# A change to a kernel

A Trainium2 kernel in raw Bass. Each change is traced through the code before it is run; then its result is given, and at the end why.

## The inputs

From the reference program:

~~~python
D_MODEL = 1024
BATCH = 1
SEQ = 1024
DEPTH = 1
DEC_BATCH = 8
DEC_SEQ = 4
PAST_LEN = 4096
PAGE_SIZE = 128
MLA_HEADS = 16
QK_NOPE = 64
QK_ROPE = 32
V_HEAD = 64
Q_LORA = 384
KV_LORA = 256
ROPE_THETA = 10000.0
Q_BLOCK = 128
ATTN_SCALE = (QK_NOPE + QK_ROPE) ** -0.5
SSM_EXPAND = 2
D_INNER = SSM_EXPAND * D_MODEL
SSM_HEADDIM = 64
SSM_HEADS = D_INNER // SSM_HEADDIM
SSM_GROUPS = 4
SSM_STATE = 128
CONV_WIDTH = 4
CONV_DIM = D_INNER + 2 * SSM_GROUPS * SSM_STATE
SSD_CHUNK = 256
D_FF = ((8 * D_MODEL // 3 + 255) // 256) * 256
ALPHA = (2.0 * DEPTH) ** 0.25
BETA = (8.0 * DEPTH) ** -0.25
IN_SPLITS = (Q_LORA, KV_LORA, QK_ROPE, D_INNER, CONV_DIM, SSM_HEADS, 2 * D_MODEL)
IN_OFFSETS = tuple(sum(IN_SPLITS[:i + 1]) for i in range(len(IN_SPLITS) - 1))
D_IN_PROJ = sum(IN_SPLITS)
kernel_name = "hybrid_mla_ssd_gated_deepnorm_step"
~~~

The reference program's inputs, by name, type and shape:

~~~text
x_prompt: float32 [1, 1024, 1024]
x_sample: float32 [8, 4, 1024]
cache_ckv: float32 [1, 320, 128, 256]
cache_kpe: float32 [1, 320, 128, 32]
state_ssm: float32 [1, 8, 32, 64, 128]
state_conv: float32 [1, 8, 3, 3072]
page_table: int32 [8, 32]
w_in: float32 [1, 1024, 7872]
b_gate: float32 [1, 2048]
q_norm_g: float32 [1, 384]
kv_norm_g: float32 [1, 256]
w_uq: float32 [1, 384, 1536]
w_ukv: float32 [1, 256, 2048]
conv_w: float32 [1, 4, 3072]
conv_b: float32 [1, 3072]
dt_bias: float32 [1, 32]
a_log: float32 [1, 32]
d_skip: float32 [1, 32]
ssm_norm_g: float32 [1, 2048]
w_branch_a: float32 [1, 1024, 1024]
w_branch_b: float32 [1, 2048, 1024]
w_out: float32 [1, 1024, 1024]
ln1_g: float32 [1, 1024]
ln1_b: float32 [1, 1024]
w_ffn_gate: float32 [1, 1024, 2816]
w_ffn_up: float32 [1, 1024, 2816]
w_ffn_down: float32 [1, 2816, 1024]
ln2_g: float32 [1, 1024]
ln2_b: float32 [1, 1024]
~~~

## The kernel

This version passes the check below. Parts that the changes do not touch are left out, as marked.

~~~python
from contextlib import ExitStack, contextmanager
import math
import numpy as np
import concourse.bass as bass
from concourse import mybir
F32 = mybir.dt.float32
F32R = mybir.dt.float32r
BF16 = mybir.dt.bfloat16
I32 = mybir.dt.int32
ALU = mybir.AluOpType
ACT = mybir.ActivationFunctionType
AX = mybir.AxisListType.X
P = 128
# ... lines 14 to 17 left out
HEADS, NOPE, ROPE, VH = 16, 64, 32, 64
QH = NOPE + ROPE
QL, KL = 384, 256
PAGE, PAST = 128, 4096
NPG = PAST // PAGE
# ... lines 23 to 28 left out
C_Q, C_KV, C_PE = 0, QL, QL + KL
# ... lines 30 to 37 left out
        self.sem, self.n, self.loops = sem, 0, []
    def value(self, back=0):
        v = self.n - back
        for reg, per, _ in self.loops:
# ... lines 42 to 46 left out
    def next(self, by=1):
        self.n += by
        return self.value()
# ... lines 50 to 65 left out
    wrong = {t.sem.name: t.n - begun[t] for t, p in per.items() if t.n - begun[t] != p}
# ... lines 67 to 74 left out
def constants():
    half = ROPE // 2
# ... lines 77 to 81 left out
    rope[1, QH:QH + half], rope[1, QH + half:P] = -np.sin(ang), np.sin(ang)
    c = {"ident": np.eye(P), "ones": np.ones((P, P))}
    at = np.arange(P)
    c["causal"] = (at[:, None] <= at[None, :]) * 1.0
    s = np.arange(NS)
    same = (s[:, None] // NT == s[None, :] // NT)
# ... lines 88 to 105 left out
    where, at = {}, 0
# ... lines 107 to 110 left out
OUTS = {"y_prompt": (1, SEQ, D_MODEL), "y_sample": (NB, NT, D_MODEL), "ckv_prompt": (1, 1, SEQ, KL),
        "kpe_prompt": (1, 1, SEQ, ROPE), "ssm_prompt": (1, 1, SH, SP_, SN), "conv_prompt": (1, 1, CW - 1, CONV),
        "ckv_sample": (1, NB, NT, KL), "kpe_sample": (1, NB, NT, ROPE), "ssm_sample": (1, NB, SH, SP_, SN),
        "conv_sample": (1, NB, CW - 1, CONV)}
def build(nc, a, o, stop=99, debug=None):
# ... lines 116 to 131 left out
    def sem(name):
        if name in taken:
            return sem(taken[name][0])
        if name not in sems:
            sems[name] = nc.alloc_semaphore(name)
        return sems[name]
# ... lines 138 to 149 left out
        if debug is not None and name in debug:
# ... lines 151 to 176 left out
        at, n = where[name]
# ... lines 178 to 180 left out
    ps = nc.alloc_psum_tensor("ps", [P, 8, 512], F32)
# ... lines 182 to 192 left out
    d_kvs = scratch("d_kvs", [KL, NS])
# ... lines 194 to 216 left out
    tokst = [sq[:, b, 0:KL + ROPE] for b in range(2)]
# ... lines 218 to 297 left out
    HT = HEADS * NT
    kvb = [ar("kvb0", [P, NPG, KL]), None]
# ... lines 300 to 303 left out
    kvt = ar("kvt", [P, 2, NPG, P])
    kpt = ar("kpt", [P, NPG // 4, P])
# ... lines 306 to 308 left out
    kts = ar("kts", [P, KL])
    pgi, pgf = ar("pgi", [P, NB], I32), ar("pgf", [P, 2, NB])
    pgx = ar("pgx", [P, 2, NB], mybir.dt.uint32)
    qcur = [ar(f"qcur{b}", [P, 6, HT]) for b in range(2)]
# ... lines 313 to 316 left out
    kvb[1], kpb[1] = ar("kvb1", [P, NPG, KL]), ar("kpb1", [P, NPG, ROPE])
    NBK = NPG // 2
    prb, prt = ar("prb", [P, NBK + 1, P]), ar("prt", [P, NBK + 1, P])
    oseq = ar("oseq", [P, NB, KL])
    ar = Arena(at_kvt)
    ukt = ar("ukt", [NOPE, HEADS, KL])
# ... lines 323 to 370 left out
    def _(sp):
# ... lines 372 to 393 left out
        for name, at, n in (("b_gate", V_GATE, 16), ("q_norm_g", V_QN, 3), ("kv_norm_g", V_KVN, 2),
                            ("ssm_norm_g", V_SSM, 16), ("ln1_g", V_L1G, 8), ("ln1_b", V_L1B, 8),
                            ("ln2_g", V_L2G, 8), ("ln2_b", V_L2B, 8)):
# ... lines 397 to 413 left out
        for j, (r0, r1) in enumerate(((R0, R1), (R1, R2))):
# ... lines 415 to 444 left out
        def step(g, c):
            _, _, l, n = step_of(g, c)
            at = slice(c * P, c * P + n)
# ... lines 448 to 510 left out
        one = lambda d, h: d[bass.ds(h, 1)].rearrange("a p n -> (a p) n")
# ... lines 512 to 543 left out
        def row_units(w, row, rows_, cols):
            return [[(columns(cols), w[bass.ds(row, rows_), c:c + cols].rearrange("(k p) n -> p k n", p=P))]
# ... lines 546 to 561 left out
        def y_and_z(g):
            for j in range(4):
                at = slice((g * 4 + j) * P, (g * 4 + j + 1) * P)
# ... lines 565 to 570 left out
        def features(d, row, units, att_g=None):
# ... lines 572 to 596 left out
    def _(pool):
# ... lines 598 to 620 left out
        def split_queries(u, s):
# ... lines 622 to 625 left out
            parts = ((slice(0, QH), slice(0, QH)), (slice(QH, QH + 16), slice(NOPE + 16, QH)), (slice(QH + 16, P), slice(NOPE, NOPE + 16)))
# ... lines 627 to 683 left out
        def cached(b, h, q):
            for dst, src in ((kvb[b], a["cache_ckv"][0]), (kpb[b], a["cache_kpe"][0])):
                pool.indirect_dma_start(
                    out=dst[:, h * NBK:(h + 1) * NBK, :].rearrange("p r c -> p (r c)"), out_offset=None,
# ... lines 688 to 714 left out
    def _(pe):
# ... lines 716 to 732 left out
        def products(b, hi, lo, xh, xl, kt, chunks, m=P, ready=None):
            n = 3 * kt
            for i in range(n):
# ... lines 736 to 739 left out
                for c, (at, width) in enumerate(chunks):
# ... lines 741 to 759 left out
        def sum_rows(i):
            b = bank_set(1)
            pe.wait_ge(sem("sq_ready"), k["sq_ready"].next())
            for c, (at, width) in enumerate(all_tokens):
# ... lines 764 to 773 left out
        def key_tile(i):
# ... lines 775 to 782 left out
            last = pe.transpose(ps[0:n, 6 + i % 2, KL:KL + ROPE], small[R0:R1, i * P:i * P + n], ident[R0:R1, R0:R1])
            last.then_inc(sem("keys_turned"), k["keys_turned"].adds(1))
        def keys_and_values(s):
            pe.wait_ge(sem("unit_split"), k["unit_split"].next())
            hi, lo = whi[s % 2], wlo[s % 2]
            for half in range(2):
                b = bank_set(1)
                view = lambda t: lambda j: t[:, j * 512 + half * P:j * 512 + (half + 1) * P]
                last = products(b, view(hi), view(lo), kn_hi, kn_lo, 2, [(0, 512), (512, 512)])
                last.then_inc(sem("sub_done"), k["sub_done"].adds(1))
                for t in range(4 * half, 4 * half + 4):
# ... lines 794 to 843 left out
        last = pe.matmul(ps[0:NS, 6, 256:288], const("same_s")[0:NS], da[0:NS, 8], start=True, stop=True)
# ... lines 845 to 852 left out
        last = pe.matmul(ps[0:SH, 7, 0:NS], da[0:NS, 8, :], const("causal_s")[0:NS], start=True, stop=True)
# ... lines 854 to 895 left out
        def ssm_main(g, c):
# ... lines 897 to 906 left out
            if c:
                pe.wait_ge(sem("ec_ready"), k["ec_ready"].next())
                for h in range(HG):
                    last = pe.matmul(out(h), state[:, h], s_e[b][:, h], start=h < 2, stop=False, skip_group_check=True)
                last.then_inc(sem("state_read"), k["state_read"].adds(1))
            pe.wait_ge(sem("g_ready"), k["g_ready"].next())
            for h in range(HG):
                last = pe.matmul(out(h), s_xd[b][:, h], s_g[b][:, h], start=c == 0 and h < 2, stop=h >= HG - 2, skip_group_check=True)
# ... lines 915 to 920 left out
        def ssm_samples(g):
# ... lines 922 to 928 left out
            for h in range(HG):
                r = 64 * (h % 2)
                pe.matmul(ps[r:r + 64, YB, h // 2 * NS:(h // 2 + 1) * NS], s_xd[b][0:NS, h], s_g[b][0:NS, h, 0:NS],
                          start=h < 2, stop=False, skip_group_check=True)
# ... lines 933 to 935 left out
            for q in range(NB):
# ... lines 937 to 939 left out
                for h in range(HG):
                    r = 64 * (h % 2)
                    col = h // 2 * NS + q * NT
                    last = pe.matmul(ps[r:r + 64, YB, col:col + NT], s_it[:, h // 2, r:r + 64], s_e[b][:, h, q * NT:(q + 1) * NT],
                                     start=False, stop=h == HG - 1, skip_group_check=True)
# ... lines 945 to 989 left out
        def scores(pp, G, i):
# ... lines 991 to 1000 left out
            last = pe.matmul(ps[:, first_bank + at // 512, at % 512:at % 512 + P], ident_b[:, :], after_b[:, :], start=False, stop=True,
                             skip_group_check=True)
# ... lines 1003 to 1007 left out
            for h in range(2):
                pe.wait_ge(sem(f"pt_read{h}"), k[f"pt_read{h}"].held())
                for c in range(c0, 4):
                    last = pe.transpose(ps[:, 4 + h, c * P:(c + 1) * P], pr[G][2 * (3 - c) + h][:, kb_ * P:(kb_ + 1) * P], ident)
                last.then_inc(sem(f"t_ready{h}"), k[f"t_ready{h}"].adds(1))
        def weigh(pp, G, kb_):
            c0 = max(kb_ - 4 * G, 0)
            first = kb_ == 4 * G + 3
            if first:
                pe.wait_ge(sem(f"o_read{G}"), k[f"o_read{G}"].held())
            for h in range(2):
                last = pe.matmul(ps[64 * h:64 * h + 64, 6 + G, c0 * P:512], vb[pp][h][:, kb_, :], ptb[kb_ % 2][h][:, c0 * P:512],
                                 start=first, stop=kb_ == 0, skip_group_check=True)
            if kb_ == 0:
                last.then_inc(sem("o_ready"), k["o_ready"].adds(1))
        def later_rows(pp, final=False):
            for i in range(8):
                scores(pp, 1, i)
                if i % 2 == 0:
                    turn_probs(0, 3 - i // 2)
                    if i:
                        weigh(pp, 0, 4 - i // 2)
                    elif not final:
                        weigh(1 - pp, 1, 0)
        def earlier_rows(pp, more=True):
            for i in range(8):
                if more:
                    scores(1 - pp, 0, i)
                turn_probs(1, 7 - i)
                if i:
                    weigh(pp, 1, 8 - i)
                else:
                    weigh(pp, 0, 0)
        per_two = {k["s_ready"]: 32, k["n_ready"]: 32, k["o_ready"]: 4} | pairs(k, {"head_full": 96, "s_read": 16, "pt_read": 24,
                   "t_ready": 24, "o_read": 2})
        for i in range(8):
            scores(0, 0, i)
        pe.wait_ge(sem("bt_read"), k["bt_read"].next())
        pe.wait_ge(sem("cb_read"), k["cb_read"].next())
        pe.wait_ge(sem("y_out"), k["y_out"].next())
        pe.wait_ge(sem("new_out"), k["new_out"].next())
        later_rows(0, True)
        with looped(pe, HEADS // 4 - 1, per_two):
            earlier_rows(0)
            later_rows(1)
            earlier_rows(1)
            later_rows(0)
        earlier_rows(0)
        later_rows(1)
        earlier_rows(1, False)
        for h in range(2):
            pe.wait_ge(sem(f"pt_read{h}"), k[f"pt_read{h}"].same())
        weigh(1, 1, 0)
        if stop < 6:
            return
        pe.wait_ge(sem("late_full"), k["late_full"].next(96))
        for b in range(2):
            pe.wait_ge(sem(f"s_read{b}"), k[f"s_read{b}"].same())
            pe.wait_ge(sem(f"pt_read{b}"), k[f"pt_read{b}"].same())
            pe.wait_ge(sem(f"o_read{b}"), k[f"o_read{b}"].same())
        for h in range(HEADS):
            for j in range(2):
                last = pe.transpose(ps[0:NOPE, h // 2, (h % 2 * 2 + j) * P:(h % 2 * 2 + j + 1) * P],
                                    wkv[:, j, h * P:h * P + NOPE], ident)
            if h % 2:
                last.then_inc(sem("uk_turned"), k["uk_turned"].adds(1))
        pe.wait_ge(sem("uk_ready"), k["uk_ready"].next(8))
        for j in range(2):
            for h in range(HEADS):
                last = pe.matmul(ps[:, j, h * NS:(h + 1) * NS], ukt[:, h, j * P:(j + 1) * P], qs[:, h, :], start=True, stop=True)
        last.then_inc(sem("lat_ready"), k["lat_ready"].adds(1))
        def turn_keys(b, i, first=False):
            if i < 2 or i == 2 + NBK // 2 * 2:
                h = 0 if i == 0 else 1
                if i < 2:
                    pe.wait_ge(sem(f"kv_full{b}{h}"), k[f"kv_full{b}{h}"].next(32))
            if not first or i >= 3:
                pe.wait_ge(sem(f"keys_read{(i + 1) % 2}"), k[f"keys_read{(i + 1) % 2}"].next())
            for r in range(4):
                if i < 2:
                    src = kpb[b][:, 16 * i + 4 * r:16 * i + 4 * r + 4, :].rearrange("p r c -> p (r c)")
                else:
                    g, j = divmod(i - 2, 2)
                    src = kvb[b][:, 4 * g + r, j * P:(j + 1) * P]
                last = pe.transpose(ps[:, 4 + i % 3, r * P:(r + 1) * P], src, ident)
            last.then_inc(sem("keys_turned4"), k["keys_turned4"].adds(1))
        def key_scores(b):
            half = lambda c, s: ps[64 * s:64 * s + 64, c, :]
            pe.wait_ge(sem("cur_ready"), k["cur_ready"].next(5))
# ... lines 1097 to 1111 stand in the diff
                    for j in range(2):
                        pe.matmul(ps[0:HT, 7, KL:KL + NS], qcur[b][:, j, :], kns[:, j, :], start=j == 0, stop=False)
                    pe.matmul(ps[0:HT, 7, KL:KL + NS], qcur[b][:, 2, :], krs[:, :], start=False, stop=True).then_inc(sem("new_ready"), k["new_ready"].adds(1))
        def turn_weights(c):
            pe.wait_ge(sem("probs_ready"), k["probs_ready"].next())
            blocks = range(4 * c, 4 * c + 4) if c < 4 else (NBK,)
            for i in blocks:
                at = ps[:, c, (i % 4) * P:(i % 4 + 1) * P] if c < 4 else ps[:, 7, 384:512]
                last = pe.transpose(at, prb[:, i, :], ident)
            last.then_inc(sem("weights_turned"), k["weights_turned"].adds(1))
        def values(b, c):
            name = "weights_read1" if c < 2 else "weights_read0"
            pe.wait_ge(sem(name), k[name].next(2 if c == 0 else 1))
            for i in range(4 * c, 4 * c + 4):
                for s in range(2):
                    last = pe.matmul(ps[64 * s:64 * s + 64, 7, 0:KL], prt[:, i, 64 * s:64 * s + 64], kvb[b][:, 8 * c + 4 * s + i % 4, :],
                                     start=i == 0, stop=i == NBK - 1 and s == 1)
            if c % 2:
                last.then_inc(sem("kv_used"), k["kv_used"].adds(1))
            if c == 3:
                pe.matmul(ps[0:64, 7, 0:KL], prt[:, NBK, 0:64], kts[:, :], start=False, stop=True)
                pe.matmul(ps[:, 7, KL:KL + 5], const("fold"), rowsum5[:, :], start=True, stop=True,
                          skip_group_check=True).then_inc(sem("olat_ready"), k["olat_ready"].adds(1))
        def sequence(b, more):
            key_scores(b)
            turns = iter(range(18))
            def turn_some(n):
                for _ in range(n if more else 0):
                    turn_keys(1 - b, next(turns))
            turn_some(7)
            for c in (4, 0, 1, 2, 3):
                turn_weights(c)
            for c, n in enumerate((2, 3, 3, 3)):
                values(b, c)
                turn_some(n)
        for i in range(18):
            turn_keys(0, i, True)
        with looped(pe, NB // 2 - 1, {k[n]: v for n, v in (("cur_ready", 10), ("keys_turned4", 36), ("scores_ready", 8), ("new_ready", 2),
                    ("probs_ready", 10), ("weights_turned", 10), ("weights_read0", 4), ("weights_read1", 6), ("keys_read0", 18), ("keys_read1", 18),
                    ("kv_used", 4), ("olat_ready", 2), ("olat_read", 2), ("kv_full00", 32), ("kv_full01", 32), ("kv_full10", 32),
                    ("kv_full11", 32))}):
            sequence(0, True)
            sequence(1, True)
        sequence(0, True)
        sequence(1, False)
        pe.wait_ge(sem("olat_read"), k["olat_read"].same())
        for q in range(NB):
            for j in range(2):
                last = pe.matmul(ps[:, 2 + j, q * HT:(q + 1) * HT], oseq[:, q, j * P:(j + 1) * P], const("fold")[:, 0:HT], start=True, stop=True)
        last.then_inc(sem("end_turned"), k["end_turned"].adds(1))
        pe.wait_ge(sem("end_read"), k["end_read"].next(2))
        for h in range(HEADS):
            r = 64 * (h % 2)
            for j in range(2):
                last = pe.matmul(ps[r:r + 64, 7, h // 2 * NS:(h // 2 + 1) * NS], wkv[:, j, h * P + NOPE:(h + 1) * P], olat[:, j, h, :],
                                 start=j == 0, stop=j == 1)
        last.then_inc(sem("os_ready"), k["os_ready"].adds(1))
        if stop < 7:
            return
        for b in range(2):
            k[f"res_free{b}"].n -= 1
        out_free[0] = "res_free"
        def ones_times(b, src, start, stop_):
            for c, (at, width) in enumerate(all_tokens):
                last = pe.matmul(ps[:, 3 * b + c, 0:width], ones, src[:, at:at + width], start=start, stop=stop_)
            return last
        def group_squares():
            pe.wait_ge(sem("res_free0"), k["res_free0"].next())
            for j in range(4):
                pe.wait_ge(sem("ssq_ready"), k["ssq_ready"].next())
                ones_times(0, sq4[j], j == 0, j == 3).then_inc(sem("ssq_used"), k["ssq_used"].adds(1))
        def group_unit(s, half, ready=None):
            pe.wait_ge(sem("unit_split"), k["unit_split"].next())
            for b in range(2):
                pe.wait_ge(sem(f"res_free{b}"), k[f"res_free{b}"].next())
                view = lambda t: lambda j: t[:, j * 256 + b * P:j * 256 + (b + 1) * P]
                last = products(b, view(whi[s]), view(wlo[s]), ahi[:, 4 * half:4 * half + 4], alo[:, 4 * half:4 * half + 4], 4, all_tokens,
                                ready=ready if b == 0 else None)
                last.then_inc(sem("res_half" if b == 0 else "unit_done"), k["res_half" if b == 0 else "unit_done"].adds(1))
        group_squares()
        for b in range(2):
            k[f"yt_free{b}"].n += 8
        for g in range(6):
            for u in range(4):
                if g < 3 and u == 2:
                    group_squares()
                if u:
                    group_unit(u % 2, g % 2)
                else:
                    group_unit(0, g % 2, ready=(lambda j: "g_split") if g < 4 else lambda j: f"yt_free{j % 2}")
        tile_split = lambda j: "g_split"
        for u in range(4):
            dense(u, u % 2, ahi, alo, KT, ready=tile_split if u == 0 else None)
        for u in range(4, 8):
            dense(u, u % 2, ahi, alo, KT)
        def layer_norm():
            pe.wait_ge(sem("srow_ready"), k["srow_ready"].next())
            pe.wait_ge(sem("res_free0"), k["res_free0"].next())
            ones_times(0, srow, True, True).then_inc(sem("mean_ready"), k["mean_ready"].adds(1))
            pe.wait_ge(sem("res_free1"), k["res_free1"].next())
            for e in range(KT):
                pe.wait_ge(sem("ssq_ready"), k["ssq_ready"].next())
                ones_times(1, sq2[:, e % 2], e == 0, e == KT - 1).then_inc(sem("ssq_used"), k["ssq_used"].adds(1))
        layer_norm()
        def gate_and_up(ready=None):
            for u in range(4):
                dense(u, u % 2, ahi, alo, KT, ready=ready if u == 0 else None)
        def down(v):
            pe.wait_ge(sem("f_split"), k["f_split"].next(2))
            for s in range(2):
                pe.wait_ge(sem("unit_split"), k["unit_split"].next())
                for e in range(4):
                    pe.wait_ge(sem(f"res_free{e % 2}"), k[f"res_free{e % 2}"].next())
                    view = lambda t: lambda j: t[:, j * 512 + e * P:j * 512 + (e + 1) * P]
                    last = products(e % 2, view(whi[s]), view(wlo[s]), fhi[:, 2 * v:2 * v + 2], flo[:, 2 * v:2 * v + 2], 2, all_tokens)
                    last.then_inc(sem("res_half" if e < 3 else "unit_done"), k["res_half" if e < 3 else "unit_done"].adds(1))
        gate_and_up(tile_split)
        with looped(pe, (NF - 1) // 2, {k["unit_split"]: 12, k["unit_done"]: 12, k["res_half"]: 12, k["f_split"]: 4,
# ... lines 1230 to 1249 left out
    def _(act):
# ... lines 1251 to 1270 left out
        def query_pair(p):
            for h, b in enumerate(head_sets(p)):
# ... lines 1273 to 1277 left out
            for h, b in enumerate(head_sets(p)):
# ... lines 1279 to 1281 left out
        def key_tile(i):
# ... lines 1283 to 1285 left out
            for part, dst in zip((tokst[i % 2][0:n, 0:KL], tokst[i % 2][0:n, KL:KL + ROPE]), to):
# ... lines 1287 to 1291 left out
        for u, to in enumerate((cq[:, 0], cq[:, 1], cq[:, 2], ckv[:, 0])):
# ... lines 1293 to 1299 left out
        for p in range(8):
            query_pair(p)
            if p == 0:
                norm_root(1, KL)
# ... lines 1304 to 1311 left out
        for s in range(4):
            for half, b in enumerate((0, 1)):
# ... lines 1314 to 1318 left out
                h = 4 * s + 2 * half
# ... lines 1320 to 1338 left out
        def x_out(half):
            act.wait_ge(sem("x_whole"), k["x_whole"].next(4))
            act.dma_start(d_x[half * 4 * P:(half + 1) * 4 * P].rearrange("(j p) n -> p j n", p=P), xo[:, :, :]).then_inc(sem("x_stored"), k["x_stored"].adds(16))
# ... lines 1342 to 1406 left out
        def ssm_samples(g):
            old_state(g, 0)
            act.wait_ge(sem("end_read"), k["end_read"].next())
            rows_ = lambda d: d.rearrange("h p n -> (h p) n")[g * 512:(g + 1) * 512, :].rearrange("(j p) n -> p j n", p=P)
            act.dma_start(rows_(o["ssm_prompt"][0, 0]), stout[:, :, :]).then_inc(sem("st_stored"), k["st_stored"].adds(16))
            for q in range(NB):
# ... lines 1413 to 1417 left out
                act.dma_start(rows_(o["ssm_sample"][0, q]), s_new[q % NEWS][:, :, :]).then_inc(sem(f"new_stored{q % NEWS}"), k[f"new_stored{q % NEWS}"].adds(16))
# ... lines 1419 to 1472 left out
        def earlier_rows(pair, more=True):
# ... lines 1474 to 1503 left out
        def keys_out(i):
            act.wait_ge(sem("keys_turned4"), k["keys_turned4"].next())
            k["keys_turned4"].n += 1
            dst = kpt[:, 0:4, :] if i == 0 else kvt[:, 0, 2 * i - 4:2 * i, :]
            act.activation(dst, ps[:, 4 + i % 3, :].rearrange("p (r n) -> p r n", n=P), ACT.Copy).then_inc(sem("keys_read0"), k["keys_read0"].adds(1))
        def sequence(more):
# ... lines 1510 to 1512 left out
            act.activation(prb[0:HT, NBK, 0:NS], snew[:, :], ACT.Exp, bias=nmax[0:HT, :], scale=SCALE,
# ... lines 1514 to 1520 left out
            for c in (2, 3):
                act.wait_ge(sem("weights_turned"), k["weights_turned"].next())
                act.activation(prt[:, 4 * c:4 * c + 4, :].rearrange("p r n -> p (r n)"), ps[:, c, :], ACT.Copy).then_inc(sem("weights_read0"), k["weights_read0"].adds(1))
# ... lines 1524 to 1527 left out
        with looped(act, NB // 2 - 1, {k["keys_turned4"]: 36, k["keys_read0"]: 18, k["max_ready"]: 2, k["probs_ready"]: 10,
                                       k["weights_turned"]: 10, k["weights_read0"]: 4}):
# ... lines 1530 to 1615 left out
    def _(dve):
# ... lines 1617 to 1675 left out
        def rotate(p):
            for h, b in enumerate((1, 0) if p == 0 else (0, 1)):
# ... lines 1678 to 1689 left out
        def key_tile(i):
# ... lines 1691 to 1695 left out
            dve.tensor_copy(tokst[i % 2][0:n], ps[0:n, 6 + i % 2, 0:KL + ROPE]).then_inc(sem("keys_out"), k["keys_out"].adds(1))
# ... lines 1697 to 1706 left out
        for s in range(4):
            for name in (("q_stored0", "q_stored1") if s == 0 else ("keys_stored0", "keys_stored1") if s == 1 else (f"v_stored{s % 2}",)):
                dve.wait_ge(sem(name), k[name].same() if s < 2 else 32)
            for v, bank in enumerate(VBANK):
# ... lines 1711 to 1714 left out
                dve.tensor_copy(vst[s % 2][:, :, 2 * v:2 * v + 2, :], ps[:, bank, :].rearrange("p (a h n) -> p h a n", a=2, n=VH)).then_inc(sem("v_read"), k["v_read"].adds(1))
# ... lines 1716 to 1745 left out
        def whole_x(half):
            for j in range(4):
                e = half * 4 + j
# ... lines 1749 to 1899 left out
        dve.tensor_copy(after_b[:, :], const("after")).then_inc(sem("bf_ready"), k["bf_ready"].adds(1))
# ... lines 1901 to 1934 left out
        def earlier_rows(more=True):
# ... lines 1936 to 1959 left out
        for b in range(2):
            dve.memset(qcur[b][:, 2:6, :], 0.0).then_inc(step.sem, step.adds(1))
# ... lines 1962 to 1964 left out
        dve.memset(prb[:, NBK, :], 0.0).then_inc(step.sem, step.adds(1))
# ... lines 1966 to 1971 left out
        def queries(b, q):
            for r in range(4):
                at = slice(32 * r, 32 * r + 32)
                dve.tensor_copy(qcur[b][at, 2 + r, :], qall[at, bass.ds(q, 1), 2, :].rearrange("p b n -> p (b n)")).then_inc(sem("cur_ready"), k["cur_ready"].adds(1))
            dve.tensor_copy(qcur[b][:, 0:2, :].rearrange("p a n -> p (a n)"),
                            qall[:, bass.ds(q, 1), 0:2, :].rearrange("p b a n -> p (b a n)")).then_inc(sem("cur_ready"), k["cur_ready"].adds(1))
        def keys_out(i):
            k["keys_turned4"].n += 1
            dve.wait_ge(sem("keys_turned4"), k["keys_turned4"].next())
            dst = kpt[:, 4:8, :] if i == 1 else kvt[:, 1, 2 * i - 6:2 * i - 2, :]
            dve.tensor_copy(dst, ps[:, 4 + i % 3, :].rearrange("p (r n) -> p r n", n=P)).then_inc(sem("keys_read1"), k["keys_read1"].adds(1))
        def sequence(b, q, more):
# ... lines 1984 to 1986 left out
            dve.tensor_tensor(snew[:, :], ps[0:HT, 7, KL:KL + NS], const("newkeys")[0:HT, bass.ds(q * NS, NS)], ALU.add).then_inc(step.sem, step.adds(1))
# ... lines 1988 to 2004 left out
            for c in (4, 0, 1):
                dve.wait_ge(sem("weights_turned"), k["weights_turned"].next())
                src, dst = (ps[:, c, :], prt[:, 4 * c:4 * c + 4, :]) if c < 4 else (ps[:, 7, 384:512], prt[:, NBK:NBK + 1, :])
                dve.tensor_copy(dst.rearrange("p r n -> p (r n)"), src).then_inc(sem("weights_read1"), k["weights_read1"].adds(1))
# ... lines 2009 to 2014 left out
            dve.tensor_reduce(total[:, :], ps[:, 7, KL:KL + 5], AX, ALU.add).then_inc(step.sem, step.adds(1))
# ... lines 2016 to 2018 left out
            dve.tensor_scalar(oseq[:, bass.ds(q, 1), :].rearrange("p a n -> p (a n)"), ps[:, 7, 0:KL], ri_[:, 0:1],
# ... lines 2020 to 2025 left out
        with looped(dve, NB // 2 - 1, {k[n]: v for n, v in (("cur_ready", 10), ("keys_turned4", 36), ("keys_read1", 18), ("scores_ready", 8),
                    ("new_ready", 2), ("max_ready", 2), ("weights_turned", 10), ("weights_read1", 6), ("olat_ready", 2), ("olat_read", 2),
# ... lines 2028 to 2112 left out
        for g, how in enumerate((add_gated, gate_add)):
# ... lines 2114 to 2145 left out
        def scale(e, g, at=0, n=TOK):
# ... lines 2147 to 2170 left out
        def down(last=False):
# ... lines 2172 to 2223 left out
~~~

## The check

Each version is built for the chip and then run in the instruction-level simulator with its race detector on. The run must end, and the outputs must be finite and agree with the reference within bounds. A version can fail by a data race, a semaphore race, a deadlock, NaN or inf, wrong values, a read of memory that it has not written, or a refusal by the build. The simulator fills memory that was never written with NaN and refuses most reads of bytes that still belong to an earlier tile.

## Change 1, to the kernel above

~~~diff
--- before.py
+++ after.py
@@ -1097,15 +1097,17 @@
             for c in range(4):
                 pe.wait_ge(sem("keys_read0"), k["keys_read0"].value(5 - 2 * c))
                 pe.wait_ge(sem("keys_read1"), k["keys_read1"].value(4 - 2 * c))
+                for i in range(4 if c == 0 else 0):
+                    for r in range(4):
+                        at, bank = slice(32 * r, 32 * r + 32), (r + i) % 4
+                        for s in range(2):
+                            pe.matmul(half(bank, s)[:, r * P:(r + 1) * P], qcur[b][at, 2 + r, :], kpt[at, 2 * bank + s, :],
+                                      start=i == 0, stop=False, skip_group_check=True)
                 for j in range(2):
                     for s in range(2):
                         g = 2 * c + s
-                        pe.matmul(half(c, s), qcur[b][:, j, :], kvt[:, j, 4 * g:4 * g + 4, :].rearrange("p r n -> p (r n)"),
-                                  start=j == 0, stop=False)
-                for r in range(4):
-                    for s in range(2):
-                        last = pe.matmul(half(c, s)[:, r * P:(r + 1) * P], qcur[b][:, 2 + r, :], kpt[:, 2 * c + s, :],
-                                         start=False, stop=r == 3)
+                        last = pe.matmul(half(c, s), qcur[b][:, j, :], kvt[:, j, 4 * g:4 * g + 4, :].rearrange("p r n -> p (r n)"),
+                                         start=False, stop=j == 1, skip_group_check=True)
                 last.then_inc(sem("scores_ready"), k["scores_ready"].adds(1))
                 if c == 0:
                     pe.wait_ge(sem("olat_read"), k["olat_read"].held())
~~~

### Trace

1. The single hunk edits `key_scores(b)`, inside `for c in range(4)`.
 - Added, at c = 0 only: 4 × 4 × 2 = 32 matmuls with K = 32. They write `half(bank, s)[:, r*P:(r+1)*P]` in PSUM banks 0 to 3, reading `qcur[b][at, 2+r, :]` and `kpt[at, 2*bank+s, :]`, with `start=i == 0`.
 - Altered: the `j` matmuls become `start=False, stop=j == 1`, gain `skip_group_check=True` and now assign `last`.
 - Removed: the eight K = 128 rope matmuls of each c. No wait or increment is added or removed.

2. Shapes and bounds. HT = 16·4 = 64. The stationary operand is [32, 64], the moving operand is [32, 128] and the output is [64, 128] at partition 64s. `kpt` is `[P, NPG // 4, P]` = [128, 8, 128], and `2*bank+s` peaks at 7. `qcur` is `[P, 6, HT]`, and 2+r peaks at 5. Both inputs start at the same partition: 0, 32, 64 or 96. The Trainium skill on the tensor engine gives 0/32/64/96 as row tile starts taken from the operands and places the column tile at the output's start partition, here 0 or 64. Row 96 is therefore a legal position. N = 128 stays inside one bank. The operands are legal by the stated rules.

3. Is the arithmetic the same? Formerly `qcur[b][:, 2 + r, :]` was contracted over 128 rows. `dve.memset(qcur[b][:, 2:6, :], 0.0)` zeroes those slots, and `queries` fills only rows `at = slice(32 * r, 32 * r + 32)` of slot 2+r. The other 96 rows added zeros. The new contraction keeps precisely rows 32r to 32r+31 of both operands. Column block r and page slot 2·bank+s are the old 2c+s with c = bank. The products match.

4. Coverage of the rotation `bank = (r + i) % 4`:
 - i = 0: (r,bank) = (0,0), (1,1), (2,2), (3,3).
 - i = 1: (0,1), (1,2), (2,3), (3,0).
 - i = 2: (0,2), (1,3), (2,0), (3,1).
 - i = 3: (0,3), (1,0), (2,1), (3,2).
 Each bank meets each r once, for both halves. Bank 1 is filled in blocks 1, 0, 3, 2.

5. Written bits. Does a `start` wipe a sibling's sum? Start is set only at i = 0, once per bank and half. It clears bank × the two quadrants of that half; s = 0 covers partitions 0-63 and s = 1 covers 64-127, so the halves do not touch each other. At i = 1 to 3 each write lands in a block whose bits are clear, so it overwrites. All 512 columns of all four banks are set after i = 3. The j = 0 matmul with `start=False` then adds to all 512 columns, and j = 1 adds again. For bank 3 this happens at c = 3, with no `start` on bank 3 in between; the c = 0 block that follows writes only `ps[0:HT, 7, KL:KL + NS]`, in bank 7. No stale score survives and no partial sum is lost. `stop` now reaches every column.

6. Is `kpt` complete at c = 0? Slots 4 to 7, formerly first used at c = 2, are now read at once. `keys_out(0)` on the scalar engine writes `kpt[:, 0:4, :]`, and `keys_out(1)` on the vector engine writes `kpt[:, 4:8, :]`. In the first sequence, `turn_keys(0, i, True)` takes `.next()` for i ≥ 3: odd i = 3..17 gives eight on keys_read0, and even i = 4..16 gives seven on keys_read1. At c = 0, `value(5)` = 3 and `value(4)` = 3. Three scalar reads are i = 0, 2, 4; three vector reads are i = 1, 3, 5. Both `kpt` writers are included. kvt blocks 0 to 7, used by g = 0 and 1, are included as well.

7. Later trips. Each further sequence adds nine waits on each semaphore, giving n = 17 and 16. Then `value(5)` = 12 = 9 + 3 and `value(4)` = 12 = 9 + 3. The same six turns are covered. At c = 3 the values are 18 and 18, all turns. The middle trips follow the same pattern, since looped counts are 18 per two sequences. The suspicion closes on `k["keys_read1"].value(4 - 2 * c)`.

8. Is the next overwrite of `kpt` still held off? The next set's turn 0 is issued by `turn_some(7)`, after `key_scores(b)`. Its `keys_turned4` increment releases `keys_out`. Matmuls complete in program order on the tensor engine, so every rope read has finished by then. The reads only moved earlier. `qcur` is likewise read no later than before, and `cur_ready.next(5)` precedes every read, covering the four rope slots and the latent copy.

9. Banks 1 to 3 are now written at c = 0. Could someone still read them? In the steady state they last held turned weights. `values` waits `weights_read1` for 2, then 1, then `weights_read0` for c = 2 and 3. The vector copies (blocks 4, 0, 1) and the scalar copies (banks 2 and 3) are therefore all awaited before the next `key_scores`. The exponentials' reads of the scores precede the `probs_ready` waits in `turn_weights`. Closed for sequences 2 to 8.

10. First sequence. Banks 0 to 7 held turned W_uk, and `uk_ready.next(8)` covers their readers. Banks 0 and 1 then hold the latent queries. The reader lines are left out, but `queries` copies `qall[:, q, 0:2, :]`, both latent halves; that copy precedes `cur_ready`, which is awaited here. Banks 2 and 3 are untouched between. Nothing printed shows an outstanding reader.

11. Consumers within the sequence. `scores_ready` still fires once per c, on the final j matmul of s = 1, so the count per two sequences remains 8. When it fires for bank 0, the remaining tensor writes go to banks 1, 2, 3 and 7. The vector engine reading bank 0 does not share a bank with them. Rope writes to banks 1 to 3 are complete by that point, and no reader of bank c is released before its own increment.

12. Row tiles. Different row tiles must not write one bank × quadrant at once. Numbering the 32 matmuls 0 to 31, bank 1 is written by r = 1 as numbers 2 and 3, then by r = 0 as numbers 8 and 9. Neighbours in the queue always go to different banks, except the two s halves of the same row tile, which use different quadrants. Is number 8 held until number 2 ends? It needs row tile 0 freed by number 0, and the skill says tiles may start about 4 ns apart, so number 2 could end some nanoseconds after number 0. Matmuls end in order, but that alone does not bar an overlap of 2 and 8.

13. Weighing step 12. The closest same-bank pair of different row tiles has four matmuls between it, and the later one also needs its own row tile free and its weights loaded. The remaining exposure is a short tail overlap on silicon. Whether the checker models it cannot be settled from the printed lines. The transition to the full K = 128 matmul of bank 0 needs all row groups, so it raises no similar question.

14. The bank 7 block at c = 0 is unchanged, with its own `start=j == 0` after `olat_read` held. It reads all 128 rows of `qcur[b][:, 2, :]`, still zero outside rows 0-31.

15. Weight of findings: values, bits, waits and counts all close. The riskiest new access is the early read of `kpt[at, 4..7]`, closed by `k["keys_read1"].value(4 - 2 * c)`. The one doubt left is two row tiles meeting in one bank, which the rotation spreads apart without a proof. The version is expected to pass; if it fails, a PSUM bank conflict is the likeliest form.

Verdict before the run: it passes the check (chance of passing: 75 in 100).

### Result

The version failed with a data race.

~~~text
PsumBankConflict: PSUM bank conflict (core 0): PE WRITE(ps) and the earlier PE WRITE(ps) both use PSUM bank 1, partitions 0-31, and nothing orders them: the earlier instruction is PE instruction #7892 and engine PE is only synchronized with PE instructions through #7877. PSUM collision: two Tensor Engine matmuls from different row tiles (stationary operands at SBUF partitions 32 and 0, tiling mode 32x64) write the same PSUM bank quadrant (partitions 0-63 and 0-63) without ordering. The PE array runs different row tiles of one tiling mode concurrently; on trn2 this is NRT error 1004 (PSUM_COLLISION) at 4 or more fp32 columns per matmul and silently wrong sums at 1-2 columns.
Prior Instruction I-10281 :  PE Matmult out=[dt.float32@ps_set+640:[[4096, 64], [1, 128]]] in=[dt.float32@kpt_153_set+33024:[[1024, 32], [1, 128]], dt.float32@qcur0_161_set+12480:[[384, 32], [1, 64]]] start_tensor_calc=True stop_tensor_calc=False tile_size=(32, 64) tile_position=(32, 0) 
Current Instruction I-10287 :  PE Matmult out=[dt.float32@ps_set+512:[[4096, 64], [1, 128]]] in=[dt.float32@kpt_153_set+256:[[1024, 32], [1, 128]], dt.float32@qcur0_161_set+128:[[384, 32], [1, 64]]] start_tensor_calc=False stop_tensor_calc=False tile_size=(32, 64) tile_position=(0, 0) 
~~~

## Trying a fix

Step 12 found it: #7892 is its number 2 (row tile 32, bank 1), I-10287 its number 8 (row tile 0), synchronized only through #7877. The repair gives each row tile its own bank, permuting key blocks in `turn_keys` and `values` and delaying `kv_used`, without a new semaphore.

~~~diff
--- before.py
+++ after.py
@@ -1089,5 +1089,5 @@
                 else:
                     g, j = divmod(i - 2, 2)
-                    src = kvb[b][:, 4 * g + r, j * P:(j + 1) * P]
+                    src = kvb[b][:, 16 * (g % 2) + 4 * r + g // 2, j * P:(j + 1) * P]
                 last = pe.transpose(ps[:, 4 + i % 3, r * P:(r + 1) * P], src, ident)
             last.then_inc(sem("keys_turned4"), k["keys_turned4"].adds(1))
@@ -1100,7 +1100,7 @@
                 for i in range(4 if c == 0 else 0):
                     for r in range(4):
-                        at, bank = slice(32 * r, 32 * r + 32), (r + i) % 4
+                        at = slice(32 * r, 32 * r + 32)
                         for s in range(2):
-                            pe.matmul(half(bank, s)[:, r * P:(r + 1) * P], qcur[b][at, 2 + r, :], kpt[at, 2 * bank + s, :],
+                            pe.matmul(half(r, s)[:, i * P:(i + 1) * P], qcur[b][at, 2 + r, :], kpt[at, 4 * s + i, :],
                                       start=i == 0, stop=False, skip_group_check=True)
                 for j in range(2):
@@ -1127,10 +1127,9 @@
             for i in range(4 * c, 4 * c + 4):
                 for s in range(2):
-                    last = pe.matmul(ps[64 * s:64 * s + 64, 7, 0:KL], prt[:, i, 64 * s:64 * s + 64], kvb[b][:, 8 * c + 4 * s + i % 4, :],
+                    last = pe.matmul(ps[64 * s:64 * s + 64, 7, 0:KL], prt[:, i, 64 * s:64 * s + 64], kvb[b][:, 16 * s + 4 * (i % 4) + c, :],
                                      start=i == 0, stop=i == NBK - 1 and s == 1)
-            if c % 2:
+            if c == 3:
                 last.then_inc(sem("kv_used"), k["kv_used"].adds(1))
-            if c == 3:
-                pe.matmul(ps[0:64, 7, 0:KL], prt[:, NBK, 0:64], kts[:, :], start=False, stop=True)
+                pe.matmul(ps[0:64, 7, 0:KL], prt[:, NBK, 0:64], kts[:, :], start=False, stop=True).then_inc(sem("kv_used"), k["kv_used"].adds(1))
                 pe.matmul(ps[:, 7, KL:KL + 5], const("fold"), rowsum5[:, :], start=True, stop=True,
                           skip_group_check=True).then_inc(sem("olat_ready"), k["olat_ready"].adds(1))
~~~

Row tile r now writes bank r alone. Bank c, half s, block i stands for key block 16s + 4i + c in the rope product, the latent product and the values, so the sums agree. Both halves of `kvb` are read until c = 3, hence both `kv_used` increments come there, with the count per sequence unchanged. The risk is a left-out line that depends on key order or on an early `kv_used`; the softmax itself likely does not. Chance of passing: 80 in 100.

The patched version passed the check.

The run confirms the cure: in the edited loop no bank is written by two different 32-row tiles, and the permuted key blocks still give the reference values; the patched version was not run on a chip. No order is added between tensor writes. Given up is the early release of the first half of `kvb`: both `kv_used` increments now come at the end of c = 3. That no left-out line depends on the key order or on an early `kv_used` was a guess, which the pass supports. No hunk was tested alone.

## Why change 1 failed

The rule, given by the message and by the Trainium skill on PSUM, is that two tensor-engine matmuls from different row tiles of one tiling mode must not write the same bank and quadrant unordered. Disjoint columns do not help. The kernel before the change used all 128 rows for each rope product, so these products had one row tile.

A chip can meet this fault: the message gives error 1004 from 4 fp32 columns up, and these matmuls have 128. Whether this pair overlaps there was not run.

The trace in hindsight. Step 13 went wrong, and the verdict of step 15 with it. Step 12 correctly said that ordered ends do "not bar an overlap of 2 and 8". Step 13 then treated distance in the queue as near-protection and left it as "a short tail overlap". Distance orders nothing: synchronization between row tiles is left to software, and the added loop contains no wait. That should have closed the question as a fault.

Step 12's remark that neighbours in the queue go to different banks, apart from the two s halves, is true but settles nothing, since each bank meets all four row tiles. Step 8's use of in-order completion for `kpt` is a separate matter and holds. Step 15 let many closed value and count checks outweigh the one open ordering question, and it wrongly called the early read of `kpt` the riskiest new access; the riskiest were the rope writes into shared banks.

To carry over. When matmuls use row tiles of fewer than 128 rows, list the row tile of every write to each PSUM bank and quadrant; if two of one tiling mode differ, look for a wait or an explicit drain that orders them, and accept neither disjoint columns nor queue distance in its place.
